# A change to a kernel

A Trainium2 kernel in raw Bass. Each change is traced through the code before it is run; then its result is given, and at the end why.

## The inputs

From the reference program:

~~~python
D_MODEL = 1024
BATCH = 1
SEQ = 256
DEPTH = 2
CHUNK = 64
N_A_LAYERS = DEPTH // 2
N_B_LAYERS = DEPTH - N_A_LAYERS
N_DENSE_LAYERS = (DEPTH + 1) // 2
N_MOE_LAYERS = DEPTH // 2
A_QK_DIM = 64
A_V_DIM = 2 * A_QK_DIM
A_HEADS = D_MODEL // (2 * A_QK_DIM)
A_QK_WIDTH = A_HEADS * 2 * A_QK_DIM
A_V_WIDTH = A_HEADS * A_V_DIM
B_HEAD_DIM = 64
B_Q_HEADS = D_MODEL // B_HEAD_DIM
B_KV_HEADS = 4
B_GROUP = B_Q_HEADS // B_KV_HEADS
WINDOW = 128
WINDOW_CHUNKS = WINDOW // CHUNK
BAND = WINDOW_CHUNKS * CHUNK
N_BUCKETS = 32
MAX_DISTANCE = 128
N_BIAS_HEADS = B_Q_HEADS
D_FF = 2816
N_EXPERTS = 8
TOP_K = 2
D_EXPERT = 3584
Q_BLOCK = 128
MOE_BLOCK = 256
ADA_SCALE = 0.5
EPS = 1e-6
NEG_INF = -1e30
kernel_name = "yoco_diffattn_swa_sink_moe_encoder"
_drawn_inputs = setup_inputs
def setup_inputs(seed: int = 0) -> dict:
    key = jax.random.key(seed)
    ks = iter(jax.random.split(key, 40))
    D = D_MODEL
    def w(shape, fan_in, scale=1.0):
        return jax.random.normal(next(ks), shape, jnp.float32) * (scale * fan_in ** -0.5)
    def gain(shape):
        return 1.0 + 0.05 * jax.random.normal(next(ks), shape, jnp.float32)
    def small(shape, s):
        return s * jax.random.normal(next(ks), shape, jnp.float32)
    return {
        "x": jax.random.normal(next(ks), (BATCH, SEQ, D), jnp.float32),
        "c": jax.random.normal(next(ks), (BATCH, D), jnp.float32),
        "ada_w": w((DEPTH, D, 6 * D), D, ADA_SCALE),
        "ada_b": small((DEPTH, 6 * D), 0.02),
        "norm_attn": gain((DEPTH, D)),
        "norm_ffn": gain((DEPTH, D)),
        "rel_bias": small((N_BUCKETS, N_BIAS_HEADS), 0.5),
        "a_w_qkv": w((N_A_LAYERS, D, 2 * A_QK_WIDTH + A_V_WIDTH), D),
        "a_q_norm": gain((N_A_LAYERS, A_QK_DIM)),
        "a_k_norm": gain((N_A_LAYERS, A_QK_DIM)),
        "a_lambda": small((N_A_LAYERS, 4, A_QK_DIM), 0.1),
        "a_subln": gain((N_A_LAYERS, A_V_DIM)),
        "a_w_o": w((N_A_LAYERS, A_V_WIDTH, D), A_V_WIDTH),
        "kv_ada_w": w((D, 2 * D), D, ADA_SCALE),
        "kv_ada_b": small((2 * D,), 0.02),
        "kv_norm": gain((D,)),
        "kv_w": w((D, 2 * B_KV_HEADS * B_HEAD_DIM), D),
        "kv_k_norm": gain((B_HEAD_DIM,)),
        "b_w_q": w((N_B_LAYERS, D, B_Q_HEADS * B_HEAD_DIM), D),
        "b_q_norm": gain((N_B_LAYERS, B_HEAD_DIM)),
        "b_sinks": small((N_B_LAYERS, B_Q_HEADS), 0.5),
        "b_w_o": w((N_B_LAYERS, B_Q_HEADS * B_HEAD_DIM, D), B_Q_HEADS * B_HEAD_DIM),
        "ffn_w_in": w((N_DENSE_LAYERS, D, 2 * D_FF), D),
        "ffn_w_out": w((N_DENSE_LAYERS, D_FF, D), D_FF),
        "moe_router_w": w((N_MOE_LAYERS, D, N_EXPERTS), D),
        "moe_router_b": small((N_MOE_LAYERS, N_EXPERTS), 0.01),
        "moe_w_in": w((N_MOE_LAYERS, N_EXPERTS, D, 2 * D_EXPERT), D),
        "moe_w_out": w((N_MOE_LAYERS, N_EXPERTS, D_EXPERT, D), D_EXPERT),
    }
def setup_inputs(seed=0):
    import zlib
    import numpy as np
    out = dict(_drawn_inputs(seed))
    spreads = {}
    factors = {'norm_attn': 3.619,
     'a_q_norm': 5.012,
     'a_k_norm': 6.124,
     'a_subln': 2.823,
     'kv_ada_b': 4.77,
     'kv_norm': 3.817,
     'kv_k_norm': 7.118,
     'b_q_norm': 8.0,
     'b_sinks': 8.0,
     'moe_router_b': 13.69}
    for name, (base, spread) in spreads.items():
        noise = np.random.default_rng([zlib.crc32(name.encode()), seed]).standard_normal(out[name].shape)
        drawn = base * np.exp(spread * noise) if base else spread * noise
        out[name] = __import__('jax').numpy.asarray(drawn.astype(out[name].dtype))
    for name, factor in factors.items():
        out[name] = (out[name] * factor).astype(out[name].dtype)
    return out
~~~

## The kernel

This version passes the check below. Parts that the changes do not touch are left out, as marked.

~~~python
import math
from contextlib import ExitStack
from itertools import islice
import concourse.bass as bass
import numpy as np
from concourse import mybir
ALU = mybir.AluOpType
ACT = mybir.ActivationFunctionType
AX = mybir.AxisListType.X
F32 = mybir.dt.float32
F32R = mybir.dt.float32r
I32 = mybir.dt.int32
P = 128
D = 1024
KT = D // P
# ... lines 16 to 21 left out
NBIAS = 16
D_FF = 2816
FC = 256
FF_STEPS = D_FF // FC
N_EXP = 8
# ... lines 27 to 32 left out
SPAN = 3 * P
S_BUFS = 4
U_QKV = 0
U_WO = U_QKV + 3 * KT
U_FF = U_WO + KT
FF_IN = KT // 2
FF_OUT = FC // P
U_KV = U_FF + FF_STEPS * (FF_IN + FF_OUT)
# ... lines 41 to 48 left out
MOD0 = (0, 1, 2, 3, 4, 6)
# ... lines 50 to 52 left out
LATE_SLOTS = MODKV + (MOD0[5],) + MOD1
# ... lines 54 to 56 left out
assert sum(FF_PRODUCTS) == (LATE_SHIFT_F + 1) * KT
S_SPARE = {"A": 5, "B": 0}
CST_IDENT, CST_TRI, CST_IOTA, CST_ONES, CST_LOWER = 0, 128, 256, 384, 512
# ... lines 60 to 73 stand in the diff
PLACE = {what: place for place, what in enumerate(RING)}
PE_PIECES = [what for what in RING if isinstance(what, tuple)
             and (what in EARLY_PE or what[0] in (SCALE_F0, "scale_f", "gate_f"))]
DVE_PIECES = [what for what in RING if isinstance(what, tuple) and what not in PE_PIECES]
DVE_EARLY = len(DVE_PIECES)
# ... lines 79 to 84 stand in the diff
def landed_at(place):
    return 16 * (place // RAW_SLOTS + 1)
class Units:
    def __init__(self, first, turn=0, per_turn=0):
        assert per_turn % RAW_SLOTS == 0
        self.first, self.turn, self.per = first, turn, per_turn
    def raw(self, k):
        return ring(self.first + k) % RAW_SLOTS
    def split(self, k):
        return (self.first + k) % SPLIT_SLOTS
    def count(self, k):
        return self.turn * self.per + (self.first + k) if self.per else self.first + k
    def landed(self, k):
        n = 16 * (ring(self.first + k) // RAW_SLOTS + 1)
        return self.turn * (16 * self.per // RAW_SLOTS) + n if self.per else n
class Chain:
    def __init__(self, engine, sem):
        self.engine, self.sem, self.n, self.base = engine, sem, 0, None
    def __call__(self, instruction):
        instruction.then_inc(self.sem, 1)
        self.n += 1
        self.engine.wait_ge(self.sem, self.n if self.base is None else self.base + self.n)
def trunk(nc, t):
    ctx = ExitStack()
    with ctx:
        def sb(name, shape, dtype=F32):
            return ctx.enter_context(nc.sbuf_tensor(name, shape, dtype))
        def sem(name):
            return ctx.enter_context(nc.semaphore(name))
        WRAW = sb("WRAW", [P, RAW_SLOTS, UNIT])
        WHI = sb("WHI", [P, SPLIT_SLOTS, UNIT], F32R)
        WLO = sb("WLO", [P, SPLIT_SLOTS, UNIT], F32R)
        MOD = sb("MOD", [P, 9, D])
        SHR = sb("SHR", [P, 4 * D])
# ... lines 119 to 121 left out
        HT_LO = sb("HT_LO", [P, KT, TB * P], F32R)
        Q = sb("Q", [P, TB, D])
# ... lines 124 to 129 left out
        gcol = sb("gcol", [P, 8])
        lamv = Q[:, 1, 512:768]
        relb = sb("relb", [32, NBIAS])
        sinks = sb("sinks", [P, NBIAS])
        wr = sb("wr", [P, KT * N_EXP])
        wr_hi = sb("wr_hi", [P, KT * N_EXP], F32R)
        wr_lo = sb("wr_lo", [P, KT * N_EXP], F32R)
        rb = sb("rb", [P, N_EXP])
# ... lines 138 to 146 left out
        tok_w = sb("tok_w", [P, TB * 2])
        pick = sb("pick", [P, 4, TB * N_EXP])
# ... lines 149 to 155 stand in the diff
        ones = CST[:, CST_ONES:CST_ONES + P]
        ADA = SHR[:, :].rearrange("p (s n) -> p s n", s=ADA_SLOTS)
        BIAS = SHR[:, :].rearrange("p (h k) -> p h k", h=NBIAS)
        GB = S[:, :, :, :].rearrange("p a b k -> p (a b k)")
        K = MOD[:, 7:9, :]
        V = H
        onehot = H[0:32, 0, 0:SPAN]
        PT = W4[:, :].rearrange("p (n m k) -> p n m k", n=2, m=2)
        def s_buf(a, n):
# ... lines 165 to 176 stand in the diff
        KV = MOD[:, 8, :].rearrange("p (i n) -> p i n", i=TB)
        KDUP = MOD[:, 6, :].rearrange("p (i j c d) -> p i j c d", i=TB, j=4, c=2)
        SEL = SHR[:, 0:2048].rearrange("p (e i s) -> p e i s", e=N_EXP, i=TB)
        by_expert = W4[0:N_EXP, 512:512 + TB * P]
        SELW = SHR[:, 2048:2304].rearrange("p (i s) -> p i s", i=TB)
        SELT = SHR[:, 2304:2560]
# ... lines 183 to 199 left out
        ada_used = sem("ada_used")
        mod_sum = sem("mod_sum")
        mod_ready = sem("mod_ready")
# ... lines 203 to 206 left out
        small_landed = sem("small_landed")
# ... lines 208 to 210 left out
        modb_landed = sem("modb_landed")
        gain_first = sem("gain_first")
        gain_landed = sem("gain_landed")
        toep_in = sem("toep_in")
        toep_mm = sem("toep_mm")
        toep_sbuf = sem("toep_sbuf")
        toep_dram = sem("toep_dram")
        lam_landed = sem("lam_landed")
        bias_landed = sem("bias_landed")
        cond_ready = sem("cond_ready")
# ... lines 221 to 287 left out
        kvw_v = t["kv_w"].rearrange("(u k p) n -> u p k n", k=2, p=P)
        SMALL = 12
# ... lines 290 to 295 stand in the diff
            with nc.allow_non_contiguous_dma(reason="short rows of c"):
                sp.dma_start(condT[:, :], t["c"].rearrange("b (p k) -> p (b k)", p=P)).then_inc(c_landed, 16)
            def slot_read(place):
                what = RING[place] if 0 <= place < len(RING) else None
                if what in PE_PIECES:
                    sp.wait_ge(ada_pe, PE_PIECES.index(what) + 1)
                elif what in DVE_PIECES:
                    sp.wait_ge(ada_used, DVE_PIECES.index(what) + 1)
                elif place >= 0:
                    sp.wait_ge(w_lo, (what if what is not None else U_MOE + place - len(RING)) + 1)
            def load_piece(what, w, col):
                place, k = PLACE[what], what[1]
                slot_read(place - RAW_SLOTS)
                sp.dma_start(WRAW[:, place % RAW_SLOTS, :],
                             w.rearrange("(p k) n -> k p n", p=P)[k][:, col:col + D]
                             ).then_inc(w_landed[place % RAW_SLOTS], 16)
# ... lines 312 to 314 left out
            def load(u, k, src, dst_shape=None):
                if u.per:
                    sp.wait_ge(w_lo, u.count(k - RAW_SLOTS) + 1)
                else:
                    slot_read(ring(u.first + k) - RAW_SLOTS)
                dst = WRAW[:, u.raw(k), :]
                if dst_shape is not None:
                    dst = dst.rearrange(*dst_shape[0], **dst_shape[1])
                sp.dma_start(dst, src).then_inc(w_landed[u.raw(k)], 16)
            u = Units(U_QKV)
# ... lines 325 to 333 stand in the diff
                if k == 4:
# ... lines 335 to 340 stand in the diff
                        sp.wait_ge(w_lo, u.count(k0 + k - RAW_SLOTS) + 1)
                    else:
                        slot_read(ring(u.first + k0 + k) - RAW_SLOTS)
                    r = u.raw(k0 + k)
                    for kt, landed in enumerate((w_landed[r], w_landed_b[r])):
                        sp.dma_start(WRAW[:, r, kt * 512:kt * 512 + 512].rearrange("p (c f) -> p c f", c=2),
                                     ffin_v[k][:, kt, :, bass.ds(s * FC, FC)]).then_inc(landed, 16)
            def ff_load_out(u, k0, s):
                for k in range(FF_OUT):
                    load(u, k0 + k, t["ffn_w_out"][0, bass.ds(s * FC + k * P, P), :])
# ... lines 351 to 356 stand in the diff
                    ff_load_in(u, 6 * b, it * 2 + (b + 1))
                    ff_load_out(u, 6 * b + FF_IN, it * 2 + b)
            ff_load_out(Units(U_KV - FF_OUT), 0, FF_STEPS - 1)
            for k in range(KT):
                load_piece(("scale_f", k), t["ada_w"][1], 4 * D)
            u = Units(U_KV)
# ... lines 363 to 378 left out
            def moe_loads(p):
# ... lines 380 to 382 left out
                sp.wait_ge(ada_pe, len(PE_PIECES))
# ... lines 384 to 397 left out
            def store(p):
                for half in range(2):
                    for i in range(TB):
                        sp.wait_ge(out_ready, 2 * TB * p + TB * half + i + 1)
                        cols = slice(half * 512, half * 512 + 512)
                        sp.dma_start(out_v[:, i, cols], X[:, i, cols]).then_inc(out_stored, 16)
                sp.wait_ge(out_stored, 32 * TB * (p + 1))
# ... lines 405 to 412 left out
        def _(pool):
            def ada_load(chunk, w, col):
                for k in range(KT):
                    n = chunk * KT + k
                    if n >= ADA_SLOTS:
                        pool.wait_ge(ada_used, DVE_EARLY + n - ADA_SLOTS + 1)
                    pool.dma_start(ADA[:, k % ADA_SLOTS, :], w.rearrange("(p k) n -> k p n", p=P)[k][:, bass.ds(col, D)]
                                   ).then_inc(ada_landed[k % ADA_SLOTS], 16)
            for rows in (MOD[:, 2:5, :], MOD[:, 6, :]):
                pool.memset(rows, 0.0).then_inc(mod_cleared, 1)
            pool.wait_ge(mod_cleared, 2)
# ... lines 424 to 438 stand in the diff
            pool.wait_ge(h_ready, 2 * TB)
            for rows in (MOD[:, 0:2, :], MOD[:, 5, :], MOD[:, 7:9, :]):
                pool.memset(rows, 0.0).then_inc(mod_cleared, 1)
# ... lines 442 to 448 left out
            pool.dma_start(GB, t["kv_norm"].rearrange("(o n) -> o n", o=1).partition_broadcast(P)
                           ).then_inc(gain_landed, 16)
            for c in range(2):
                ada_load(c, t["kv_ada_w"], c * D)
            ada_load(2, t["ada_w"][0], 5 * D)
            for c in range(4):
                ada_load(3 + c, t["ada_w"][1], c * D)
# ... lines 456 to 463 stand in the diff
            pool.wait_ge(attn["B"]["pt_psum"], TB * HEADS)
            pool.dma_start(GB, t["norm_ffn"][1:2, :].partition_broadcast(P)).then_inc(gain_landed, 16)
            def gathered(dst, rows, index, landed):
                pool.indirect_dma_start(dst, None, rows.ap(), bass.IndirectOffsetOnAxis(ap=index, axis=0)
# ... lines 468 to 497 left out
        def _(act):
# ... lines 499 to 501 left out
            def hi(u, *units):
                for k in units:
                    act.wait_ge(w_landed[u.raw(k)], u.landed(k))
                    if u.first + k >= SPLIT_SLOTS:
                        act.wait_ge(w_used, u.count(k - SPLIT_SLOTS) + 1)
                    nc.scalar.activation(WHI[:, u.split(k), :], WRAW[:, u.raw(k), :], ACT.Copy
                                         ).then_inc(w_hi, 1)
# ... lines 509 to 530 left out
            def mod_rows(slot, bank, halves_before):
                act.wait_ge(mod_sum, halves_before + 2)
                nc.scalar.activation(MOD[:, slot, :], pair(bank), ACT.Copy).then_inc(mod_ready, 2)
            def ada_row(g, bank):
                chunk, name = GROUPS[g]
                act.wait_ge(ada_pe, PE_PIECES.index((name, KT - 1)) + 1)
                nc.scalar.activation(MOD[:, LATE_SLOTS[chunk], :], pair(bank), ACT.Copy
                                     ).then_inc(mod_ready, 2)
            def row_half(a, half):
                name, slot = ATTN_ROW[a]
                if half == 0:
                    act.wait_ge(scale_psum, "AB".index(a) + 1)
                else:
                    act.wait_ge(ada_pe, PE_PIECES.index((name, KT - 1)) + 1)
                nc.scalar.activation(MOD[:, slot, half * 512:half * 512 + 512], PS[:, 7, :], ACT.Copy
                                     ).then_inc(mod_ready, 1)
            def ht_his(use, scale=None):
                for b in range(4):
                    act.wait_ge(ht_psum, 4 * use + b + 1)
                    nc.scalar.activation(
                        HT_HI[:, 2 * b:2 * b + 2, :].rearrange("p k s -> p (k s)"), PS[:, b, :], ACT.Copy,
                        **({} if scale is None else dict(scale=scale))).then_inc(ht_hi, 1)
            def transposed(first, dst_of, col, banks, total):
                for n, bank in enumerate(banks):
                    act.wait_ge(total, first + n + 1)
                    nc.scalar.activation(dst_of(n), PS[:, bank, :], ACT.Copy, scale=gcol[:, col:col + 1]
                                         ).then_inc(qkt_ready if total is qkt_psum else kbt_ready, 1)
            def attention(a):
# ... lines 559 to 571 left out
                def copy_pt(n):
# ... lines 573 to 577 left out
                    nc.scalar.activation(PT[:, n % 2, 0:maps, 0:span],
                                         PS[:, 4 + n % 2, :].rearrange("p (m k) -> p m k", m=2)[:, 0:maps, 0:span],
                                         ACT.Copy).then_inc(sems["pt_ready"], 1)
# ... lines 581 to 602 left out
            act.dma_start(relb[:, :], t["rel_bias"]).then_inc(toep_in, 16)
            act.dma_start(onehot, t["onehot"]).then_inc(toep_in, 16)
            act.dma_start(X[:, :, :], x_v).then_inc(x_landed, 16)
            act.dma_start(CST[:, :], t["cst"]).then_inc(cst_landed, 16)
            act.dma_start(lamv, t["a_lambda"].rearrange("l a d -> l (a d)").partition_broadcast(P)
                          ).then_inc(lam_landed, 16)
            act.wait_ge(c_landed, 16)
            nc.scalar.activation(condT[:, :], condT[:, :], ACT.Silu).then_inc(cond_ready, 1)
            act.wait_ge(mod_clear, 1)
# ... lines 612 to 658 stand in the diff
            act.wait_ge(w_used, U_QKV + 2 * KT)
            block_squares(lambda i: pair(2 * i), D, 3, 16)
            hi(u, *range(20, 24))
            transposed(0, lambda n: Q[:, n // 2, (n % 2) * 512:(n % 2) * 512 + 512], 0, range(0, 4), qkt_psum)
            hi(u, 24, 25)
            transposed(4, lambda n: K[:, n // 2, (n % 2) * 512:(n % 2) * 512 + 512], 1, range(0, 4), qkt_psum)
            hi(u, 26, 27)
            load_table(ACT.Exp)
            act.wait_ge(w_used, U_WO)
            for i in range(TB):
                nc.scalar.activation(V[:, i, :], pair(4 + 2 * i), ACT.Copy).then_inc(v_copied, 1)
            attention("A")
# ... lines 671 to 680 stand in the diff
            load_table(ACT.Silu)
            def f_silu(u, k):
                act.wait_ge(w_used, u.count(k) + 1)
                nc.scalar.activation(FSIL, PS[:, 0:2, 0:FC], ACT.Silu).then_inc(silu_ready, 1)
            def f_at(n):
                act.wait_ge(at_psum, n)
                nc.scalar.activation(AT_HI[:, :], PS[:, 2, :], ACT.Copy).then_inc(at_hi, 1)
            def mod_half(chunk, half):
                act.wait_ge(mod_sum, 2 * (ADA_EARLY + chunk) + 1 + half)
                row = MOD[:, LATE_SLOTS[chunk], half * 512:half * 512 + 512]
                nc.scalar.activation(row, PS[:, 3, :], ACT.Copy).then_inc(mod_ready, 1)
# ... lines 692 to 705 left out
            first = U_FF + FF_IN
# ... lines 707 to 733 left out
            nc.scalar.activation(wr_hi[:, :], wr[:, :], ACT.Copy).then_inc(wr_hi_ready, 1)
# ... lines 735 to 740 left out
            nc.scalar.activation(by_expert, PS[0:N_EXP, 4, 0:TB * P], ACT.Copy).then_inc(r_sbuf, 1)
# ... lines 742 to 744 left out
            def moe(p):
# ... lines 746 to 755 left out
                def at(s):
                    act.wait_ge(e_at_psum, s + (steps0 + 1))
                    nc.scalar.activation(AT_HI[:, :], PS[:, 2, :], ACT.Copy).then_inc(e_at_hi, 1)
# ... lines 759 to 778 left out
                nc.scalar.activation(SELT, PS[:, 7, 0:TB * P], ACT.Copy).then_inc(selt_ready, 1)
# ... lines 780 to 789 left out
        def _(dve):
            chain = Chain(dve, dve_chain)
            V_ = nc.vector
            def bc(ap, n):
                return ap.unsqueeze(2).broadcast_to([ap.shape[0], ap.shape[1], n])
            def lo(u, *units):
                for k in units:
                    dve.wait_ge(w_hi, u.count(k) + 1)
                    V_.tensor_tensor(WLO[:, u.split(k), :], WRAW[:, u.raw(k), :],
                                     f32(WHI[:, u.split(k), :]), ALU.subtract).then_inc(w_lo, 1)
            def early_product(n):
# ... lines 801 to 808 left out
                else:
                    V_.scalar_tensor_tensor(row, piece, condT[:, k:k + 1], row, ALU.mult, ALU.add
                                            ).then_inc(ada_used, 1)
            def products(chunk, row, ks):
                for k in ks:
                    n = chunk * KT + k
                    dve.wait_ge(ada_landed[n % ADA_SLOTS], 16 * (n // ADA_SLOTS + 1))
                    dve.wait_ge(ada_used, DVE_EARLY + n)
                    V_.scalar_tensor_tensor(row, ADA[:, k % ADA_SLOTS, :], condT[:, k:k + 1], row,
                                            ALU.mult, ALU.add).then_inc(ada_used, 1)
# ... lines 819 to 828 left out
            def fold(scale_slot, scale, gains):
                if gains == 1:
                    dve.wait_ge(gain_first, 16)
                else:
                    dve.wait_ge(gain_landed, 16 * (gains - 1))
                V_.scalar_tensor_tensor(MOD[:, scale_slot, :], scale, 1.0, GB,
                                        ALU.add, ALU.mult).then_inc(gain_used, 1)
            def norm(scale_slot, shift, gains):
                dve.wait_ge(gain_used, gains)
# ... lines 838 to 842 left out
            def ht_los(use, scale=None):
                for b in range(4):
                    dve.wait_ge(ht_hi, 4 * use + b + 1)
                    dst = HT_LO[:, 2 * b:2 * b + 2, :].rearrange("p k s -> p (k s)")
                    high = f32(HT_HI[:, 2 * b:2 * b + 2, :].rearrange("p k s -> p (k s)"))
                    if scale is None:
                        V_.tensor_tensor(dst, PS[:, b, :], high, ALU.subtract).then_inc(ht_lo, 1)
# ... lines 850 to 852 left out
            def head_norm(count, heads, width, src_of, dst_of, done, squares_wide=None):
                for i in range(TB):
# ... lines 855 to 861 left out
                    V_.reciprocal(ss[:, i, 0:heads], ss[:, i, 0:heads]).then_inc(sq_read, 1)
# ... lines 863 to 866 left out
            def attention(a):
                sems = attn[a]
                def biased(n):
# ... lines 870 to 883 left out
                    else:
                        chain(V_.tensor_reduce(mx, buf[:, :, 0:span], axis=AX, op=ALU.max, negate=True))
                        V_.tensor_tensor(nm, mx, sinks[:, 2 * h:2 * h + 2], ALU.min).then_inc(sems["negmax"], 1)
# ... lines 887 to 901 left out
                def scaled_o(n):
                    i, h = n // HEADS, n % HEADS
                    dve.wait_ge(sems["pv"], n + 1)
                    V_.tensor_tensor(Q[:, i, h * P:(h + 1) * P].rearrange("p (m d) -> p m d", m=2),
                                     PS[:, 6, 0:P].rearrange("p (m d) -> p m d", m=2),
                                     bc(sm[:, n % S_BUFS, 8:10], 64), ALU.mult).then_inc(sems["o_ready"], 1)
# ... lines 908 to 921 left out
                    chain(V_.tensor_tensor(tmp_of(i), banks_of(i), MOD[:, gate_slot, :], ALU.mult))
                    V_.tensor_tensor(X[:, i, :], X[:, i, :], tmp_of(i), ALU.add).then_inc(x_new, 1)
            def pair(b):
                return PS[:, b:b + 2, :].rearrange("p b n -> p (b n)")
            V_.memset(MOD[:, 7:9, :], 0.0).then_inc(mod_clear, 1)
            dve.wait_ge(cond_ready, 1)
            for n in range(0, 4):
                early_product(n)
            dve.wait_ge(lam_landed, 16)
            lv = lamv.rearrange("p (a b d) -> p a b d", a=2, b=2)
# ... lines 932 to 936 left out
            V_.tensor_scalar(nx[:, :, 1:2], nx[:, :, 0:1], 1.0 / D, EPS, ALU.mult, ALU.add).then_inc(var_ready, 1)
# ... lines 938 to 940 left out
            chain(V_.reciprocal(nx[:, :, 1:2], nx[:, :, 1:2]))
            dve.wait_ge(mod_sum, 2)
# ... lines 943 to 949 stand in the diff
                                              ALU.mult, ALU.mult))
# ... lines 951 to 966 stand in the diff
            dve.wait_ge(small_landed, 16 * SMALL)
            chain(V_.tensor_scalar(sinks[:, :], sinks[:, :], -1.0, None, ALU.mult))
# ... lines 969 to 1001 stand in the diff
                dve.wait_ge(silu_ready, n)
# ... lines 1003 to 1008 left out
            first = U_FF + FF_IN
# ... lines 1010 to 1028 left out
            dve.wait_ge(w_used, U_KV)
            dve.wait_ge(mod_ready, MOD_READY_EARLY + 2 * LATE_SHIFT_F)
# ... lines 1031 to 1050 left out
            V_.tensor_tensor(wr_lo[:, :], wr[:, :], f32(wr_hi[:, :]), ALU.subtract).then_inc(wr_ready, 1)
            dve.wait_ge(w_used, U_MOE)
            residual(lambda i: pair(4 + 2 * i), MOD1[2], lambda i: H[:, i, :])
            dve.wait_ge(mod_ready, MOD_READY_EARLY + 2 * (LATE_SCALE_F + 1))
# ... lines 1055 to 1062 left out
            small = rt[:, 6, :]
# ... lines 1064 to 1081 left out
            V_.tensor_tensor(ex, logits, bc(small[:, 0:2], N_EXP), ALU.subtract).then_inc(r_shift, 1)
# ... lines 1083 to 1091 left out
            V_.tensor_scalar(flag[:, :], small[0:1, 6:7], float(P), None, ALU.is_gt).then_inc(flag_ready, 1)
            def moe(p):
# ... lines 1094 to 1101 left out
                def rows():
# ... lines 1103 to 1225 left out
        def _(pe):
            def mm(out, a, b, start=True, stop=True):
                return nc.tensor.matmul(out, a, b, start=start, stop=stop)
# ... lines 1229 to 1234 left out
            def project(u, k0, bank, ks=range(KT)):
                for k in ks:
                    split_ready(u, k0 + k)
                    s = u.split(k0 + k)
                    for i in range(TB):
                        rows = slice(i * P, i * P + P)
                        for half in range(2):
                            cols = slice(half * 512, half * 512 + 512)
                            last = split_mm(PS[:, bank + 2 * i + half, :], HT_HI[:, k, rows], HT_LO[:, k, rows],
                                            WHI[:, s, cols], WLO[:, s, cols], k == 0, k == KT - 1)
                    last.then_inc(w_used, 1)
# ... lines 1246 to 1261 left out
            def keep_clock(bank, count):
                for _ in range(count):
                    mm(PS[:, bank, :], HT_HI[:, 0, 0:P], HT_HI[:, 0:2, :].rearrange("p k s -> p (k s)"))
            def row_pieces(a, n):
# ... lines 1266 to 1269 left out
                if n == 0:
                    if half:
                        pe.wait_ge(mod_ready, 1 if a == "A" else MOD_READY_B + 1)
# ... lines 1273 to 1284 left out
            def attention(a):
                sems = attn[a]
                def logits(n):
# ... lines 1288 to 1290 left out
                    for m in range(2):
                        rows = slice(m * 64, m * 64 + 64)
# ... lines 1293 to 1335 left out
                for n in range(n_all):
# ... lines 1337 to 1339 left out
                    if n:
                        products(n - 1)
# ... lines 1342 to 1353 stand in the diff
                for half in range(2):
                    mm(PS[:, bank + half, :], ones, MOD[:, 7 + c, half * 512:half * 512 + 512], True, False)
            pe.wait_ge(ada_used, KT)
            for half in range(2):
                mm(PS[:, 6 + half, :], ones, MOD[:, MOD0[1], half * 512:half * 512 + 512], False, True
# ... lines 1359 to 1366 left out
            pe.wait_ge(ada_used, 2 * KT - len(EARLY_PE))
# ... lines 1368 to 1370 left out
            def mod_sums(c, slot, bank):
                pe.wait_ge(ada_used, KT * (c + 1) - len(EARLY_PE))
                for half in range(2):
                    mm(PS[:, bank + half, :], ones, MOD[:, slot, half * 512:half * 512 + 512]
                       ).then_inc(mod_sum, 1)
# ... lines 1376 to 1396 left out
            block_transposes(Q, 0, qkt_psum)
            project(u, 2 * KT, 4, range(4, 6))
            pe.wait_ge(qkt_ready, 4)
            block_transposes(K, 0, qkt_psum)
            project(u, 2 * KT, 4, range(6, KT))
            pe.wait_ge(qkt_ready, 8)
# ... lines 1403 to 1416 stand in the diff
                for k in ks:
                    split_ready(u, k0 + k)
                    s = u.split(k0 + k)
                    for kt in range(2):
                        cols, kk = slice(kt * 512, kt * 512 + 512), 2 * k + kt
                        for i in range(TB):
                            rows = slice(i * P, i * P + P)
# ... lines 1424 to 1433 left out
            def f_out(u, k0, c, start, stop):
                split_ready(u, k0)
                s = u.split(k0)
                for i in range(TB):
                    rows = slice(c * 256 + i * P, c * 256 + i * P + P)
# ... lines 1439 to 1444 left out
            def mod_half(chunk, half):
                if half == 0:
                    pe.wait_ge(ada_used, DVE_EARLY + (chunk + 1) * KT)
                pe.wait_ge(mod_ready, MOD_READY_EARLY + 2 * chunk + half)
                row = MOD[:, LATE_SLOTS[chunk], half * 512:half * 512 + 512]
                mm(PS[:, 3, :], ones, row).then_inc(mod_sum, 1)
            u = Units(U_FF)
            f_in(u, 0, range(4), True, False)
            first = U_FF + FF_IN
# ... lines 1454 to 1475 left out
            pe.wait_ge(mod_ready, MOD_READY_EARLY + 2 * LATE_SHIFT_F)
            mod_sums(ADA_EARLY + LATE_SHIFT_F, MOD1[3], 2)
            ada_on_pe(0, 0)
            pe.wait_ge(mod_ready, MOD_READY_EARLY + 2 * (LATE_SCALE_F + 1))
# ... lines 1480 to 1482 left out
            for k in range(KT // 2):
                split_ready(u, k)
                s = u.split(k)
                for kt in range(2):
                    cols, kk = slice(kt * 512, kt * 512 + 512), 2 * k + kt
                    for i in range(TB):
                        rows = slice(i * P, i * P + P)
# ... lines 1490 to 1503 left out
            keep_clock(3, 24)
            pe.wait_ge(qk_norm, 6)
            pe.wait_ge(kbt_ready, 2)
            block_transposes(Q, 0, qkt_psum)
            pe.wait_ge(qkt_ready, 12)
            attention("B")
            ht_transposes(Q, attn["B"]["o_ready"], (HEADS, TB * HEADS))
# ... lines 1511 to 1516 stand in the diff
            for k in range(KT):
# ... lines 1518 to 1532 left out
            mm(PS[:, 6, 16:24], ones, m1, False, True).then_inc(pos_psum, 1)
            def moe(p):
# ... lines 1535 to 1573 left out
                def e_out(u, k0, s, start, stop):
                    pe.wait_ge(e_at, s + (steps0 + 1))
                    for c in range(4):
                        split_ready(u, k0 + c)
                        slot, rows = u.split(k0 + c), slice(c * P, (c + 1) * P)
# ... lines 1579 to 1622 left out
                for half in range(2):
                    pe.wait_ge((ey_half, ey_ready)[half], (p + 1, N_EXP * (p + 1) + 1)[half])
                    cols = slice(half * 512, half * 512 + 512)
                    for i in range(TB):
                        mm(PS[:, SCATTER[i] + half, :], SELT[:, i * P:(i + 1) * P], Y[:, cols]).then_inc(sc_psum, 1)
# ... lines 1628 to 1643 left out
def constants():
# ... lines 1645 to 1652 left out
    onehot = np.zeros((32, SPAN), np.float32)
# ... lines 1654 to 1671 left out
~~~

## The check

Each version is built for the chip and then run in the instruction-level simulator with its race detector on. The run must end, and the outputs must be finite and agree with the reference within bounds. A version can fail by a data race, a semaphore race, a deadlock, NaN or inf, wrong values, a read of memory that it has not written, or a refusal by the build. The simulator fills memory that was never written with NaN and refuses most reads of bytes that still belong to an earlier tile.

## Change 1, to the kernel above

~~~diff
--- before.py
+++ after.py
@@ -60,14 +60,16 @@
 CST_COLS = 512 + N_EXP * N_EXP
 EARLY_PE = ((0, 3), (0, 6), (0, 7))
 SCALE_F0 = 4
+GATE_AT = tuple(range(4, 20, 2))
 def ring_order():
     order = [(1, k) for k in range(KT)] + [(0, k) for k in range(KT)]
     for n in range(3 * KT):
-        if 4 <= n < 20:
-            order.append((2 + (n - 4) // KT, (n - 4) % KT))
+        if n in GATE_AT:
+            order.append((2, GATE_AT.index(n)))
         order.append(n)
     order += list(range(U_WO, U_WO + 4)) + [(SCALE_F0, k) for k in range(KT)]
-    order += list(range(U_WO + 4, U_KV)) + [("scale_f", k) for k in range(KT)]
+    order += list(range(U_WO + 4, U_FF)) + [(3, k) for k in range(KT)]
+    order += list(range(U_FF, U_KV)) + [("scale_f", k) for k in range(KT)]
     order += list(range(U_KV, U_BO + 5)) + [("gate_f", k) for k in range(KT)]
     return order + list(range(U_BO + 5, U_MOE))
 RING = ring_order()
@@ -79,6 +81,8 @@
 ATTN_ROW = {"A": (SCALE_F0, MOD0[SCALE_F0]), "B": ("gate_f", LATE_SLOTS[LATE_GATE_F])}
 GROUPS = ((LATE_SCALE_F, "scale_f"),)
 MOD_READY_EARLY = 6
+TOEP_COPIES = 32
+TOEP_HEADS = P // TOEP_COPIES
 MOD_READY_B = MOD_READY_EARLY + 2 * (LATE_SCALE_F + 1)
 def ring(unit):
     return PLACE[unit] if unit < U_MOE else len(RING) + unit - U_MOE
@@ -149,7 +153,7 @@
         PS = ctx.enter_context(nc.psum_tensor("PS", [P, 8, 512], F32))
         H_ROWS = nc.dram_tensor("h_rows", (TB * P, D), F32)
         Y_ROWS = nc.dram_tensor("y_rows", ((N_EXP - 1) * P, D), F32)
-        TOEP = nc.dram_tensor("toep_rows", (NBIAS, P, SPAN), F32)
+        TOEP = nc.dram_tensor("toep_rows", (NBIAS * TOEP_COPIES, SPAN), F32)
         ident = CST[:, CST_IDENT:CST_IDENT + P]
         tri = CST[:, CST_TRI:CST_TRI + P]
         iota = CST[:, CST_IOTA:CST_IOTA + P]
@@ -165,12 +169,7 @@
             if n % S_BUFS < 2:
                 return S[:, n % S_BUFS, :, :]
             return MOD[:, S_SPARE[a], :].rearrange("p (n m k) -> p n m k", n=2, m=2)[:, n % 2, :, :]
-        TOEP_ROWS = ((SHR[:, 0:10 * SPAN], 0, 10), (Q[:, :, :].rearrange("p i n -> p (i n)")[:, 0:4 * SPAN], 10, 14),
-                     (MOD[:, 5, 0:2 * SPAN], 14, 16))
-        def toep_row(h):
-            for rows, first, end in TOEP_ROWS:
-                if first <= h < end:
-                    return rows[:, (h - first) * SPAN:(h - first + 1) * SPAN]
+        TOEP_ROWS = SHR[:, 0:NBIAS // TOEP_HEADS * SPAN].rearrange("p (g k) -> p g k", k=SPAN)
         FSIL = Q[:, 0, 0:512].rearrange("p (i f) -> p i f", i=TB)
         FACT = Q[:, 0, 512:1024].rearrange("p (i f) -> p i f", i=TB)
         KBT = MOD[:, 7, :].rearrange("p (j k) -> p j k", j=4)
@@ -290,6 +289,22 @@
         def overflow_flag(engine):
             engine.wait_ge(flag_ready, 1)
             return engine.value_load(flag[0:1, 0:1], min_val=0, max_val=1)
+        small = [
+            (gcol[0:64, 0:1], t["a_q_norm"].rearrange("l d -> d l")),
+            (gcol[64:128, 0:1], t["a_q_norm"].rearrange("l d -> d l")),
+            (gcol[0:64, 1:2], t["a_k_norm"].rearrange("l d -> d l")),
+            (gcol[64:128, 1:2], t["a_k_norm"].rearrange("l d -> d l")),
+            (gcol[:, 2:3], t["a_subln"].rearrange("l d -> d l")),
+            (gcol[0:64, 3:4], t["b_q_norm"].rearrange("l d -> d l")),
+            (gcol[64:128, 3:4], t["b_q_norm"].rearrange("l d -> d l")),
+            (gcol[0:64, 4:5], t["kv_k_norm"].rearrange("(d o) -> d o", o=1)),
+            (gcol[64:128, 4:5], t["kv_k_norm"].rearrange("(d o) -> d o", o=1)),
+            (sinks[:, :], t["b_sinks"].partition_broadcast(P)),
+            (rb[:, :], t["moe_router_b"].partition_broadcast(P)),
+            (wr[:, :].rearrange("p (k e) -> p k e", k=KT),
+             t["moe_router_w"].rearrange("l (k p) e -> p (l k) e", p=P)),
+        ]
+        assert len(small) == SMALL
         block = ctx.enter_context(nc.Block())
         @block.sync
         def _(sp):
@@ -325,9 +340,8 @@
             for g in range(3):
                 for k in range(KT):
                     n = g * KT + k
-                    if 4 <= n < 20:
-                        c = 2 + (n - 4) // KT
-                        load_piece((c, (n - 4) % KT), t["ada_w"][0], c * D)
+                    if n in GATE_AT:
+                        load_piece((2, GATE_AT.index(n)), t["ada_w"][0], 2 * D)
                     load(u, n, t["a_w_qkv"][0, k * P:(k + 1) * P, g * D:(g + 1) * D])
             u = Units(U_WO)
             for k in range(KT):
@@ -335,6 +349,8 @@
                     for kt in range(KT):
                         load_piece((SCALE_F0, kt), t["ada_w"][0], SCALE_F0 * D)
                 load(u, k, t["a_w_o"][0, k * P:(k + 1) * P, :])
+            for k in range(KT):
+                load_piece((3, k), t["ada_w"][0], 3 * D)
             def ff_load_in(u, k0, s):
                 for k in range(FF_IN):
                     if u.per:
@@ -351,6 +367,7 @@
             ff_load_in(Units(U_FF), 0, 0)
             first = U_FF + FF_IN
             sp.wait_ge(ada_pe, PE_PIECES.index((SCALE_F0, KT - 1)) + 1)
+            sp.wait_ge(ada_used, DVE_EARLY)
             with sp.Fori(0, (FF_STEPS - 1) // 2) as it:
                 u = Units(first, it, RAW_SLOTS)
                 for b in range(2):
@@ -424,15 +441,19 @@
             pool.dma_start(MOD[0:1, 2:5, :], t["ada_b"][0:1, 2 * D:5 * D].rearrange("o (c n) -> o c n", c=3)
                            ).then_inc(modb_landed, 16)
             pool.dma_start(MOD[0:1, 6, :], t["ada_b"][0:1, 5 * D:6 * D]).then_inc(modb_landed, 16)
+            for dst, src in small:
+                with nc.allow_non_contiguous_dma(reason="short columns of gains"):
+                    pool.dma_start(dst, src).then_inc(small_landed, 16)
             pool.wait_ge(ada_used, 10)
-            for rows, first, end in TOEP_ROWS:
-                pool.wait_ge(toep_sbuf, end)
-                pool.dma_start(TOEP.ap()[first:end].rearrange("h p k -> p h k"),
-                               rows.rearrange("p (h k) -> p h k", k=SPAN)).then_inc(toep_dram, 16)
-            pool.wait_ge(toep_dram, 16 * len(TOEP_ROWS))
-            bias_src = bass.AP(TOEP, P - 1, [[SPAN - 1, P], [P * SPAN, NBIAS], [1, 2 * P]])
-            pool.dma_start(BIAS, bias_src).then_inc(bias_landed, 16)
-            pool.wait_ge(bias_landed, 16)
+            pool.wait_ge(toep_sbuf, NBIAS // TOEP_HEADS)
+            pool.dma_start(TOEP.ap().rearrange("(g p) k -> p g k", p=P), TOEP_ROWS).then_inc(toep_dram, 16)
+            pool.wait_ge(toep_dram, 16)
+            def load_bias():
+                for a in range(0, P, TOEP_COPIES):
+                    src = bass.AP(TOEP, P - 1 - a, [[SPAN - 1, TOEP_COPIES], [TOEP_COPIES * SPAN, NBIAS], [1, 2 * P]])
+                    pool.dma_start(BIAS[a:a + TOEP_COPIES, :, :], src).then_inc(bias_landed, 16)
+            load_bias()
+            pool.wait_ge(bias_landed, 16 * TOEP_HEADS)
             pool.memset(BIAS[0:64, :, 192:256], NEG).then_inc(bias_masked, 1)
             pool.wait_ge(attn["A"]["pt_psum"], TB * HEADS)
             pool.dma_start(GB, t["norm_ffn"][0:1, :].partition_broadcast(P)).then_inc(gain_landed, 16)
@@ -456,8 +477,8 @@
             pool.wait_ge(gain_used, 3)
             pool.dma_start(GB, t["norm_attn"][1:2, :].partition_broadcast(P)).then_inc(gain_landed, 16)
             pool.wait_ge(ada_used, DVE_EARLY + (LATE_SHIFT_F + 1) * KT)
-            pool.dma_start(BIAS, bias_src).then_inc(bias_landed, 16)
-            pool.wait_ge(bias_landed, 32)
+            load_bias()
+            pool.wait_ge(bias_landed, 32 * TOEP_HEADS)
             pool.memset(BIAS[0:64, :, 192:256], NEG).then_inc(bias_masked, 1)
             pool.memset(BIAS[0:64, :, 0:64], NEG).then_inc(bias_masked, 1)
             pool.memset(BIAS[64:128, :, 0:128], NEG).then_inc(bias_masked, 1)
@@ -612,47 +633,26 @@
             act.dma_start(MOD[0:1, 7:9, :], t["ada_b"][0:1, 0:2 * D].rearrange("o (c n) -> o c n", c=2)
                           ).then_inc(modb_first, 16)
             act.dma_start(GB, t["norm_attn"][0:1, :].partition_broadcast(P)).then_inc(gain_first, 16)
-            def toep_copies(hs):
-                for h in hs:
-                    act.wait_ge(toep_mm, h + 1)
-                    nc.scalar.activation(toep_row(h), PS[:, h % 4, 0:SPAN], ACT.Copy).then_inc(toep_sbuf, 1)
-            toep_copies(range(0, 8))
+            for g in range(NBIAS // TOEP_HEADS):
+                act.wait_ge(toep_mm, g + 1)
+                nc.scalar.activation(TOEP_ROWS[:, g, :], PS[:, g, 0:SPAN], ACT.Copy).then_inc(toep_sbuf, 1)
             act.wait_ge(x_landed, 16)
             for i in range(TB):
                 squares(X[:, i, :], i)
-            toep_copies(range(8, NBIAS))
             act.wait_ge(sq_read, 1)
             nc.scalar.activation(neglam[:, 0:2], neglam[:, 0:2], ACT.Exp).then_inc(sq_ready, 1)
             act.wait_ge(cst_landed, 16)
             load_table(ACT.Sqrt)
-            small = [
-                (gcol[0:64, 0:1], t["a_q_norm"].rearrange("l d -> d l")),
-                (gcol[64:128, 0:1], t["a_q_norm"].rearrange("l d -> d l")),
-                (gcol[0:64, 1:2], t["a_k_norm"].rearrange("l d -> d l")),
-                (gcol[64:128, 1:2], t["a_k_norm"].rearrange("l d -> d l")),
-                (gcol[:, 2:3], t["a_subln"].rearrange("l d -> d l")),
-                (gcol[0:64, 3:4], t["b_q_norm"].rearrange("l d -> d l")),
-                (gcol[64:128, 3:4], t["b_q_norm"].rearrange("l d -> d l")),
-                (gcol[0:64, 4:5], t["kv_k_norm"].rearrange("(d o) -> d o", o=1)),
-                (gcol[64:128, 4:5], t["kv_k_norm"].rearrange("(d o) -> d o", o=1)),
-                (sinks[:, :], t["b_sinks"].partition_broadcast(P)),
-                (rb[:, :], t["moe_router_b"].partition_broadcast(P)),
-                (wr[:, :].rearrange("p (k e) -> p k e", k=KT),
-                 t["moe_router_w"].rearrange("l (k p) e -> p (l k) e", p=P)),
-            ]
-            assert len(small) == SMALL
-            for dst, src in small:
-                with nc.allow_non_contiguous_dma(reason="short columns of gains"):
-                    act.dma_start(dst, src).then_inc(small_landed, 16)
             root(nx[:, :, 1:2])
+            u = Units(U_QKV)
+            hi(u, 0, 1)
             ht_his(0)
-            u = Units(U_QKV)
             def block_squares(banks_of, width, count, heads):
                 for i in range(TB):
                     act.wait_ge(sq_read, count + i)
                     nc.scalar.activation(W4[:, 0:width], banks_of(i), ACT.Square).then_inc(sq_ready, 1)
                     root(ss[:, i, 0:heads])
-            hi(u, *range(0, 14))
+            hi(u, *range(2, 14))
             act.wait_ge(w_used, U_QKV + KT)
             block_squares(lambda i: pair(4 + 2 * i), D, 1, 16)
             hi(u, *range(14, 20))
@@ -671,10 +671,10 @@
             act.wait_ge(attn["A"]["o_ready"], TB * HEADS)
             block_squares(lambda i: Q[:, i, :], D, 5, 8)
             mod_rows(MOD0[2], 4, 4)
-            mod_rows(MOD0[3], 6, 6)
             ht_his(1, scale=gcol[:, 2:3])
             hi(u, *range(28, 32))
             hi_ff_in(u, range(32, 36), 0, True)
+            mod_rows(MOD0[3], 2, 6)
             act.wait_ge(x_new, 2)
             norm_root()
             ht_his(2)
@@ -943,7 +943,7 @@
             fold(MOD0[1], pair(6), 1)
             for n in range(KT + 2, 2 * KT - len(EARLY_PE)):
                 early_product(n)
-            dve.wait_ge(toep_mm, NBIAS)
+            dve.wait_ge(toep_mm, NBIAS // TOEP_HEADS)
             dve.wait_ge(gain_used, 1)
             for i in range(TB):
                 chain(V_.scalar_tensor_tensor(H[:, i, :], X[:, i, :], nx[:, i, 1:2], MOD[:, MOD0[1], :],
@@ -951,16 +951,18 @@
             dve.wait_ge(mod_sum, 4)
             for i in range(TB):
                 V_.tensor_tensor(H[:, i, :], H[:, i, :], pair(4), ALU.add).then_inc(h_ready, 1)
+            u = Units(U_QKV)
+            lo(u, 0, 1)
             ht_los(0)
-            u = Units(U_QKV)
             dve.wait_ge(modb_landed, 32)
             rest = iter(range(2 * KT - len(EARLY_PE), DVE_EARLY))
             def lo_and_products(k, n):
                 lo(u, k)
                 for piece in islice(rest, n):
                     early_product(piece)
-            for k in range(0, 4):
-                lo(u, k)
+            lo(u, 2, 3)
+            for k in range(4, 14):
+                lo_and_products(k, k in GATE_AT)
             dve.wait_ge(sq_ready, 1)
             chain(V_.tensor_tensor(neglam[:, 2:3], neglam[:, 1:2], neglam[:, 0:1], ALU.subtract))
             chain(V_.tensor_scalar(neglam[:, 2:3], neglam[:, 2:3], -LAM_INIT, None, ALU.add))
@@ -969,33 +971,34 @@
             chain(V_.tensor_scalar(gcol[:, 0:1], gcol[:, 0:1], 64 ** -0.5, None, ALU.mult))
             chain(V_.tensor_scalar(gcol[:, 3:4], gcol[:, 3:4], 64 ** -0.5, None, ALU.mult))
             chain(V_.tensor_scalar(gcol[:, 2:3], gcol[:, 2:3], 1.0 - LAM_INIT, None, ALU.mult))
-            for k in range(4, 14):
-                lo_and_products(k, 1)
-            dve.wait_ge(toep_dram, 16 * len(TOEP_ROWS))
             def heads_of(ap, h):
                 return ap.rearrange("p (h d) -> p h d", h=h)
             head_norm(1, 16, 64, lambda i: heads_of(pair(4 + 2 * i), 16),
                       lambda i: [heads_of(Q[:, i, :], 16)], qk_norm)
             for k in range(14, 20):
-                lo_and_products(k, 1)
+                lo_and_products(k, k in GATE_AT)
             head_norm(3, 16, 64, lambda i: heads_of(pair(2 * i), 16),
                       lambda i: [heads_of(K[:, i, :], 16)], qk_norm)
             for k in range(20, 24):
                 lo(u, k)
-            assert next(rest, None) is None
             lo(u, *range(24, 28))
-            dve.wait_ge(bias_landed, 16)
+            dve.wait_ge(bias_landed, 16 * TOEP_HEADS)
             dve.wait_ge(bias_masked, 1)
             attention("A")
             dve.wait_ge(attn["A"]["o_ready"], TB * HEADS)
             head_norm(5, 8, P, lambda i: heads_of(Q[:, i, :], 8), lambda i: [heads_of(Q[:, i, :], 8)], h_ready)
             ht_los(1, scale=gcol[:, 2:3])
-            lo(u, *range(28, 36))
+            lo(u, 28, 29)
+            lo_and_products(30, 4)
+            lo_and_products(31, 4)
+            assert next(rest, None) is None
+            lo(u, *range(32, 36))
             dve.wait_ge(w_used, U_FF)
-            dve.wait_ge(mod_ready, MOD_READY_EARLY)
+            dve.wait_ge(mod_ready, MOD_READY_EARLY - 2)
             residual(lambda i: pair(4 + 2 * i), MOD0[2], lambda i: H[:, i, :])
             fold(MOD0[4], MOD[:, MOD0[4], :], 2)
             rms(4)
+            dve.wait_ge(mod_ready, MOD_READY_EARLY)
             norm(MOD0[4], MOD[:, MOD0[3], :], 2)
             ht_los(2)
             def f_act(n):
@@ -1342,12 +1345,11 @@
                     row_pieces(a, n)
                 products(n_all - 1)
             pe.wait_ge(toep_in, 32)
-            def toep_products(hs):
-                for h in hs:
-                    if h >= 4:
-                        pe.wait_ge(toep_sbuf, h - 3)
-                    mm(PS[:, h % 4, 0:SPAN], relb[:, h:h + 1].broadcast_to([32, P]), onehot).then_inc(toep_mm, 1)
-            toep_products(range(NBIAS))
+            for g in range(NBIAS // TOEP_HEADS):
+                heads = relb[:, g * TOEP_HEADS:(g + 1) * TOEP_HEADS]
+                mm(PS[:, g, 0:SPAN], heads.unsqueeze(2).broadcast_to([32, TOEP_HEADS, TOEP_COPIES]), onehot
+                   ).then_inc(toep_mm, 1)
+            pe.wait_ge(toep_sbuf, NBIAS // TOEP_HEADS)
             pe.wait_ge(cst_landed, 16)
             pe.wait_ge(modb_first, 16)
             for c, bank in ((1, 6), (0, 4)):
@@ -1403,14 +1405,14 @@
             attention("A")
             mod_sums(2, MOD0[2], 4)
             pe.wait_ge(attn["A"]["o_ready"], TB * HEADS)
-            pe.wait_ge(mod_ready, 2)
-            mod_sums(3, MOD0[3], 6)
             keep_clock(0, 24)
             ht_transposes(Q, h_ready, (3, 4))
             pe.wait_ge(ht_lo, 8)
+            pe.wait_ge(mod_ready, MOD_READY_EARLY - 2)
+            project(Units(U_WO), 0, 4)
+            mod_sums(3, MOD0[3], 2)
+            keep_clock(0, 40)
             pe.wait_ge(mod_ready, MOD_READY_EARLY)
-            project(Units(U_WO), 0, 4)
-            keep_clock(3, 44)
             ht_transposes(H, h_ready, (5, 6))
             pe.wait_ge(ht_lo, 12)
             def f_in(u, k0, ks, first, last):
@@ -1511,6 +1513,7 @@
             pe.wait_ge(ht_lo, 24)
             project(Units(U_BO), 0, 4)
             pe.wait_ge(mod_ready, MOD_READY_EARLY + 2 * (LATE_GATE_F + 1))
+            keep_clock(3, 44)
             ht_transposes(H, h_ready, (11, 12))
             pe.wait_ge(ht_lo, 28)
             pe.wait_ge(wr_ready, 1)
~~~

### Trace

1. Hunks in diff order.
- `ring_order`: pieces `(2,k)` go at even units 4..18, and `(3,k)` move between U_WO+7 and U_FF.
- `TOEP_COPIES` 32 and `TOEP_HEADS` 4 are new; TOEP becomes [512, 384] in DRAM.
- `TOEP_ROWS` uses SHR only; Q and MOD slot 5 are dropped.
- The `small` list moves to the outer scope and its DMAs from ACT to Pool.
- SP loads follow the new ring, with a new `sp.wait_ge(ada_used, DVE_EARLY)` before the Fori.
- Pool: one TOEP store, and four bias loads on `bias_landed`, twice.
- ACT: four Toeplitz copies, units 0 and 1 split early, `mod_rows(MOD0[3], 2, 6)` moved.
- DVE: `lo` and products reordered, the `toep_dram` wait removed, `mod_ready` waits split.
- PE: four Toeplitz matmuls, `mod_sums(3)` into banks 2 and 3, `keep_clock` changes.

2. Ring counts. `Units(first, it, RAW_SLOTS)` covers two steps of 4+2 units per turn, so RAW_SLOTS is 12. Eight pieces leave the QKV stretch and eight enter before U_FF, so every place from U_FF on is unchanged, as are the `landed` counts in the loop. DVE_PIECES stays 8+5+8+8 = 29 long, in the order (1), (0), (2), (3).

3. Do SP's load order and the ring agree? Yes: units 0..3, `(2,0)`, 4, 5, `(2,1)`, 6, ..., `(2,7)`, 18..23; then U_WO..+3, eight SCALE_F0 pieces, U_WO+4..+7, eight `(3,k)`, U_FF. The loops issue the same sequence.

4. Does `rest` match? It runs from 13 to 28. `lo_and_products(k, k in GATE_AT)` passes a bool, which `islice` takes as 0 or 1. Trips 4, 6, 8, 10, 12 consume 13..17, and 14, 16, 18 consume 18..20: pieces `(2,0..7)`. Units 30 and 31 take four each, 21..28: pieces `(3,0..7)`. The assertion then finds nothing left.

5. Is a raw slot overwritten early? `(3,k)` is 12 places after `(SCALE_F0,k)`, so `slot_read` waits `ada_pe` at 3+k+1. U_FF+j follows U_WO+4+j and waits for its `w_lo`. In the Fori, U_FF+4+k for k=0..7 lands in the slot of `(3,k)`, whose release the loop's own `w_lo` wait does not express. The added `sp.wait_ge(ada_used, DVE_EARLY)` requires all 29 products, which closes that.

6. Can this reordering deadlock? Loading unit 0 (place 16) needs `(1,4)` consumed, which DVE does before H. ACT's `hi(u, 0, 1)` comes after `root`, so DVE's norm does not depend on it; DVE's `lo(u, 0, 1)` then precedes `ht_los(0)`. `(3,0)` needs SCALE_F0 consumed by PE in attention A, and U_WO+4..7 need `lo` of 24..27, issued before attention. `lo(31)` precedes the last four products, so `project(Units(U_WO), 0, 4)` can finish without `mod_sums(3)`. The `hi_ff_in` of 32..35 depends on landed U_FF units and `w_used` from that project, never on its later `mod_rows`. No cycle appears.

7. `mod_ready` and banks. On ACT, `row_half` gives 2, `mod_rows(MOD0[2], 4, 4)` gives 4, and `mod_rows(MOD0[3], 2, 6)` gives 6. PE waits for 4 before writing banks 4..7; that covers the bank 4/5 copy and both bank 7 copies, replacing the removed wait for 2. `mod_sums(3)` writes banks 2 and 3 after `ht_lo` 8, so the high and low readers are done, and waits `ada_used` 8·4−3 = 29, so row 3 is complete. ACT waits `mod_sum` 8 before overwriting that row. Meanwhile `keep_clock(0, 40)` writes bank 0 only, and `pe.wait_ge(mod_ready, MOD_READY_EARLY)` precedes transposes into banks 0..3. The Trainium skill on PSUM makes two engines in one bank and quadrant an error; this order keeps them apart.

8. DVE reads slots 2 and 4 after `mod_ready` 4, written by then, and waits for 6 before `norm` reads slot 3. `rms(4)` sits before that wait, while ACT reaches `mod_rows(3)` before its `x_new` wait, so no mutual wait forms.

9. Toeplitz geometry. `heads.unsqueeze(2).broadcast_to([32, 4, 32])` gives 128 stationary columns, column hh·32+c, with steps 1 and 0; moving is [32, 384], output 384 fp32 in one bank. It stays an fp32 SBUF operand with partitions in dim 0. Group g goes to bank g; PE waits `toep_sbuf` 4 before proceeding. The store maps partition p, group g to row 128g+p = 32(4g+hh)+c. Bias partition a+c, head h reads c·383+h·32·384+127−a+j, namely row 32h+c, column 127−(a+c)+j. At a+c=0, j=255 that is column 382; at 127, j=0 it is 0. These are the old values, inside each row.

10. Is SHR overwritten while being stored? Pool waits `toep_dram` 16 before `load_bias`. Four loads sum to 64, waited as `16 * TOEP_HEADS`; the second round reaches 128, waited as `32 * TOEP_HEADS`. Full totals do not depend on partial DMA counts, in line with the Trainium skill on DMA semaphores. The masks follow Pool's full wait.

11. The dropped DVE `toep_dram` wait guarded Q, no longer a Toeplitz buffer. H overlays `onehot`, and DVE still waits `toep_mm` 4, the last matmul, before writing H.

12. Small DMAs. Pool issues them before `pool.wait_ge(ada_used, 10)`; no destination overlays another buffer. DVE waits `16 * SMALL` = 192 before scaling `gcol`, and `head_norm` follows, so ACT's scaled reads come after. The `sq_ready` wait for 1 may now see later counts, but those increments come from the same in-order ACT queue, so the first is always included.

13. The last `keep_clock(3, 44)` follows `ht_lo` 24 and `project`; bank 3's readers are done and HT_HI is rewritten only after the following transposes.

14. Weighing: no fault was found. The riskiest new access is the Fori's overwrite of `(3,k)` slots, closed by `sp.wait_ge(ada_used, DVE_EARLY)`. The remaining doubt is the builder's acceptance of the three-dimensional broadcast stationary operand and the left-out helper lines. The forecast is a pass.

Verdict before the run: it passes the check (chance of passing: 81 in 100).

### Result

The version was refused by the build.

~~~text
AssertionError: matmul: the stationary operand (lhsT) lowers to [[16, 32], [1, 4], [0, 32]], which must be a [K, M] pattern with exactly one free dimension (got 3 dims including the partition dim); slice or rearrange lhsT so its free dims merge (the compiler back end: "RHS AP can only have one free dimension")
  line 1672, in kernel: trunk(nc, t)
  line 1228, in trunk: @block.tensor
  line 1350, in _: mm(PS[:, g, 0:SPAN], heads.unsqueeze(2).broadcast_to([32, TOEP_HEADS, TOEP_COPIES]), onehot
  line 1231, in mm: return nc.tensor.matmul(out, a, b, start=start, stop=stop)
~~~

## Trying a fix

Step 9 took the operand for legal and step 14 kept only a doubt. `heads.unsqueeze(2).broadcast_to([32, TOEP_HEADS, TOEP_COPIES])` is line 1350's operand. In `[[16, 32], [1, 4], [0, 32]]`, the first pair is 32 partitions of a 16-wide `relb` row; the others are four heads at step 1 and 32 copies at step 0. Steps 1 and 0 cannot merge, so two free dimensions remain. The old `relb[:, h:h+1].broadcast_to([32, P])` had one. The change's four-head grouping set this off. A repair must write the copies out in memory, 512 columns, so that each group is one run of 128. ACT can do this once into SHR columns 1536 to 2047, beyond TOEP_ROWS and free until the bias load. Sixteen matmuls at partition offsets would also serve, but would give up the four-matmul form. No other printed matmul has this slip.

~~~diff
--- before.py
+++ after.py
@@ -171,4 +171,5 @@
             return MOD[:, S_SPARE[a], :].rearrange("p (n m k) -> p n m k", n=2, m=2)[:, n % 2, :, :]
         TOEP_ROWS = SHR[:, 0:NBIAS // TOEP_HEADS * SPAN].rearrange("p (g k) -> p g k", k=SPAN)
+        TOEP_HEAD_COLS = SHR[0:32, NBIAS // TOEP_HEADS * SPAN:NBIAS // TOEP_HEADS * SPAN + NBIAS * TOEP_COPIES]
         FSIL = Q[:, 0, 0:512].rearrange("p (i f) -> p i f", i=TB)
         FACT = Q[:, 0, 512:1024].rearrange("p (i f) -> p i f", i=TB)
@@ -446,5 +447,5 @@
                     pool.dma_start(dst, src).then_inc(small_landed, 16)
             pool.wait_ge(ada_used, 10)
-            pool.wait_ge(toep_sbuf, NBIAS // TOEP_HEADS)
+            pool.wait_ge(toep_sbuf, NBIAS // TOEP_HEADS + 1)
             pool.dma_start(TOEP.ap().rearrange("(g p) k -> p g k", p=P), TOEP_ROWS).then_inc(toep_dram, 16)
             pool.wait_ge(toep_dram, 16)
@@ -634,4 +635,8 @@
                           ).then_inc(modb_first, 16)
             act.dma_start(GB, t["norm_attn"][0:1, :].partition_broadcast(P)).then_inc(gain_first, 16)
+            act.wait_ge(toep_in, 32)
+            nc.scalar.activation(TOEP_HEAD_COLS.rearrange("p (h c) -> p h c", h=NBIAS),
+                                 relb[:, :].unsqueeze(2).broadcast_to([32, NBIAS, TOEP_COPIES]), ACT.Copy
+                                 ).then_inc(toep_sbuf, 1)
             for g in range(NBIAS // TOEP_HEADS):
                 act.wait_ge(toep_mm, g + 1)
@@ -1346,9 +1351,8 @@
                 products(n_all - 1)
             pe.wait_ge(toep_in, 32)
+            pe.wait_ge(toep_sbuf, 1)
             for g in range(NBIAS // TOEP_HEADS):
-                heads = relb[:, g * TOEP_HEADS:(g + 1) * TOEP_HEADS]
-                mm(PS[:, g, 0:SPAN], heads.unsqueeze(2).broadcast_to([32, TOEP_HEADS, TOEP_COPIES]), onehot
-                   ).then_inc(toep_mm, 1)
-            pe.wait_ge(toep_sbuf, NBIAS // TOEP_HEADS)
+                mm(PS[:, g, 0:SPAN], TOEP_HEAD_COLS[:, g * P:(g + 1) * P], onehot).then_inc(toep_mm, 1)
+            pe.wait_ge(toep_sbuf, NBIAS // TOEP_HEADS + 1)
             pe.wait_ge(cst_landed, 16)
             pe.wait_ge(modb_first, 16)
~~~

Each stationary slice now has one free dimension of 128 contiguous columns, with the same head order. `toep_sbuf` counts the expansion first, so the final waits become 5 while PE starts at 1. The overwrite by the bias load follows PE's reads through `toep_mm`, the ACT copies and Pool's wait. No cycle or new allocation arises. The remaining risk is a second fault in the large reordering that the early refusal hid. Chance of passing: 77 in 100.

The patched version passed the check.

The pass confirms that an operand of 128 adjacent columns is accepted and that the expansion through SHR is ordered well enough for the check; the patched version was not run on a chip. The patch cures the fault and keeps the four matmuls, at the price of one ACT copy that they wait for. "A repair must write the copies out in memory" is too strong: the alternative that the same paragraph names, sixteen matmuls at partition offsets, writes none, but was not tried.

## Why change 1 failed

The build's message gives the deciding rule: the stationary operand must be a [K, M] pattern with exactly one free dimension. Two free dimensions with counts above 1 merge only if the outer step equals the inner step times the inner count; here that would need 1 = 0·32.

Before the change, `relb[:, h:h+1].broadcast_to([32, P])` repeated one head per matmul, so its free pattern was the single run [0, 128].

On a chip. The build refuses this version, so no program exists and nothing reaches a chip.

The trace in hindsight. Step 9 went wrong. It wrote "128 stationary columns, column hh·32+c, with steps 1 and 0", which already holds the deciding fact, then closed legality with "It stays an fp32 SBUF operand with partitions in dim 0". That checks dtype, memory and partitions, but not the number of free dimensions. Comparing the removed `broadcast_to([32, P])` with the new pair of steps would have shown that the operand changed form.

Step 14 named "the three-dimensional broadcast stationary operand" as a remaining doubt but did not test it, and forecast a pass. It also said that no fault was found.

The column order and the row and column arithmetic of step 9 hold; the patched version keeps both and passes.

To carry over. When a change gives a matmul a new stationary operand, write out its [step, count] pairs and check that the free dimensions merge into one; a step-1 dimension outside a step-0 dimension, both with counts above 1, does not merge with it.
